# A change to a kernel

A Trainium2 kernel in Tile. Each change is traced through the code before it is run; then its result is given, and at the end why.

## The inputs

From the reference program:

~~~python
D_MODEL = 1024
BATCH = 1
SEQ = 2048
DEPTH = 1
HEAD_DIM = 64
DIFF_WIDTH = D_MODEL // 2
N_DIFF_HEADS = DIFF_WIDTH // (2 * HEAD_DIM)
SB_WIDTH = D_MODEL - DIFF_WIDTH
N_SB_HEADS = SB_WIDTH // HEAD_DIM
MIX_WIDTH = DIFF_WIDTH + SB_WIDTH
D_FF = 4 * D_MODEL
Q_BLOCK = 128
EPS = 1e-6
LAMBDA_STD = 0.1
kernel_name = "hymba_diffattn_stickbreaking_sqrelu"
_first_inputs = setup_inputs
_narrow_inputs = setup_inputs
_drawn_inputs = setup_inputs
def setup_inputs(seed: int = 0) -> dict:
    key = jax.random.key(seed)
    ks = jax.random.split(key, 14)
    f32 = jnp.float32
    n = jax.random.normal
    return {
        "x": n(ks[0], (BATCH, SEQ, D_MODEL), f32),
        "attn_norm": 1.0 + 0.02 * n(ks[1], (DEPTH, D_MODEL), f32),
        "w_in": n(ks[2], (DEPTH, D_MODEL, 3 * MIX_WIDTH), f32) * D_MODEL ** -0.5,
        "lambda_q1": LAMBDA_STD * n(ks[3], (DEPTH, HEAD_DIM), f32),
        "lambda_k1": LAMBDA_STD * n(ks[4], (DEPTH, HEAD_DIM), f32),
        "lambda_q2": LAMBDA_STD * n(ks[5], (DEPTH, HEAD_DIM), f32),
        "lambda_k2": LAMBDA_STD * n(ks[6], (DEPTH, HEAD_DIM), f32),
        "diff_subln": 1.0 + 0.02 * n(ks[7], (DEPTH, 2 * HEAD_DIM), f32),
        "sb_subln": 1.0 + 0.02 * n(ks[8], (DEPTH, HEAD_DIM), f32),
        "w_out": n(ks[9], (DEPTH, MIX_WIDTH, D_MODEL), f32) * MIX_WIDTH ** -0.5,
        "mlp_norm": 1.0 + 0.02 * n(ks[10], (DEPTH, D_MODEL), f32),
        "w_up": n(ks[11], (DEPTH, D_MODEL, D_FF), f32) * D_MODEL ** -0.5,
        "w_down": n(ks[12], (DEPTH, D_FF, D_MODEL), f32) * D_FF ** -0.5,
        "final_norm": 1.0 + 0.02 * n(ks[13], (D_MODEL,), f32),
    }
def setup_inputs(seed=0):
    import zlib
    import numpy as np
    out = dict(_first_inputs(seed))
    spreads = {}
    factors = {'lambda_q1': 4.452,
     'lambda_k1': 3.228,
     'lambda_q2': 8.0,
     'diff_subln': 5.945,
     'sb_subln': 5.279,
     'mlp_norm': 3.765,
     'final_norm': 2.734}
    for name, (base, spread) in spreads.items():
        noise = np.random.default_rng([zlib.crc32(name.encode()), seed]).standard_normal(out[name].shape)
        drawn = base * np.exp(spread * noise) if base else spread * noise
        out[name] = __import__('jax').numpy.asarray(drawn.astype(out[name].dtype))
    for name, factor in factors.items():
        out[name] = (out[name] * factor).astype(out[name].dtype)
    return out
def setup_inputs(seed=0):
    out = dict(_narrow_inputs(seed))
    wider = {'lambda_q2': 12.0, 'diff_subln': 4.01, 'sb_subln': 4.01, 'final_norm': 3.07}
    for name, times in wider.items():
        mean = out[name].mean()
        out[name] = (mean + times * (out[name] - mean)).astype(out[name].dtype)
    return out
def setup_inputs(seed=0):
    import zlib
    import numpy as np
    out = dict(_drawn_inputs(seed))
    spreads = {}
    factors = {'lambda_q2': 8.0}
    for name, (base, spread) in spreads.items():
        noise = np.random.default_rng([zlib.crc32(name.encode()), seed]).standard_normal(out[name].shape)
        drawn = base * np.exp(spread * noise) if base else spread * noise
        out[name] = __import__('jax').numpy.asarray(drawn.astype(out[name].dtype))
    for name, factor in factors.items():
        out[name] = (out[name] * factor).astype(out[name].dtype)
    return out
~~~

## The kernel

This version passes the check below.

~~~python
import math
from contextlib import ExitStack
import concourse.bass as bass
import concourse.tile as tile
from concourse import mybir
from concourse._compat import with_exitstack
F32 = mybir.dt.float32
F32R = mybir.dt.float32r
BF16 = mybir.dt.bfloat16
ACTF = mybir.ActivationFunctionType
ALU = mybir.AluOpType
AX = mybir.AxisListType
PSUM = bass.MemoryType.PSUM
DRAM = bass.MemoryType.DRAM
P = 128
S = 2048
D = 1024
DFF = 4096
HD = 64
NB = 4
BW = 512
NQ = BW // P
KD = D // P
EPS = 1e-6
LAM_INIT = 0.8 - 0.6 * math.exp(-0.3 * 0)
NDIFF = 4
NSB = 8
@with_exitstack
def layer_kernel(ctx: ExitStack, tc: tile.TileContext, a: dict, out: bass.AP):
    nc = tc.nc
    vec, act, pool, pe, sp = nc.vector, nc.scalar, nc.gpsimd, nc.tensor, nc.sync
    const = ctx.enter_context(tc.tile_pool(name="const", bufs=1))
    dram = ctx.enter_context(tc.tile_pool(name="scratch", bufs=1, space=DRAM))
    psp = ctx.enter_context(tc.tile_pool(name="psp", bufs=2, space=PSUM))
    xp = ctx.enter_context(tc.tile_pool(name="xp", bufs=1))
    wp = ctx.enter_context(tc.tile_pool(name="wp", bufs=1))
    tiny = ctx.enter_context(tc.tile_pool(name="tiny", bufs=4))
    def dma(out, in_):
        f = [x.bitcast(F32) if x.dtype == F32R else x for x in (out, in_)]
        sp.dma_start(out=f[0], in_=f[1])
    def ps(tag, bufs=2):
        return psp.tile([P, BW], F32, tag=tag, name=tag, bufs=bufs)
    tmp_ctx = ExitStack()
    tmp_ = tmp_ctx.enter_context(tc.tile_pool(name="setup", bufs=1))
    ident = const.tile([P, P], F32, name="ident")
    dma(ident, a["ident"])
    maskf = tmp_.tile([P, P], F32, name="maskf")
    dma(maskf, a["mask"])
    offs = const.tile([P, NDIFF, NB], F32, name="offs")
    dma(offs, a["offs"])
    g_diff0 = const.tile([P, 1], F32, name="g_diff0")
    dma(g_diff0, a["diff_subln"].rearrange("o p -> p o"))
    g_sb = const.tile([P, 1], F32, name="g_sb")
    for i in range(2):
        dma(g_sb[i * HD:(i + 1) * HD], a["sb_subln"].rearrange("o p -> p o"))
    lqk = tmp_.tile([P, 4, HD], F32, name="lqk")
    for i, n in enumerate(("lambda_q1", "lambda_k1", "lambda_q2", "lambda_k2")):
        dma(lqk[:, i], a[n].to_broadcast([P, HD]))
    rows0 = tmp_.tile([2 * (NDIFF + 1), BW], F32, name="rows0")
    dma(rows0, a["rows"].rearrange("h r q -> (h r) q"))
    identb = const.tile([P, P], BF16, name="identb")
    vec.tensor_copy(out=identb, in_=ident)
    mask = const.tile([P, P], BF16, name="mask")
    vec.tensor_copy(out=mask, in_=maskf)
    ones2 = const.tile([P, 2], F32, name="ones2")
    pool.memset(ones2, 1.0)
    oneh = const.tile([P, 2], F32, name="oneh")
    pool.memset(oneh, 0.0)
    pool.memset(oneh[0:HD, 0:1], 1.0)
    pool.memset(oneh[HD:P, 1:2], 1.0)
    mhalf = const.tile([P, 1], F32, name="mhalf")
    pool.memset(mhalf, -0.5)
    g_diff = const.tile([P, 1], F32, name="g_diff")
    vec.tensor_scalar(out=g_diff, in0=g_diff0, scalar1=1.0 - LAM_INIT, scalar2=None, op0=ALU.mult)
    lprod = tmp_.tile([P, 2, HD], F32, name="lprod")
    lsum = const.tile([P, 2], F32, name="lsum")
    vec.tensor_tensor(out=lprod, in0=lqk[:, 0::2], in1=lqk[:, 1::2], op=ALU.mult)
    vec.tensor_reduce(out=lsum, in_=lprod, axis=AX.X, op=ALU.add)
    lexp = const.tile([P, 2], F32, name="lexp")
    act.activation(out=lexp, in_=lsum, func=ACTF.Exp)
    neglam = const.tile([P, 1], F32, name="neglam")
    vec.tensor_tensor(out=neglam, in0=lexp[:, 1:2], in1=lexp[:, 0:1], op=ALU.subtract)
    vec.tensor_scalar(out=neglam, in0=neglam, scalar1=-LAM_INIT, scalar2=None, op0=ALU.add)
    rowsr = tmp_.tile([2 * (NDIFF + 1), BW], F32R, name="rowsr")
    vec.tensor_copy(out=rowsr, in_=rows0)
    d_rows = dram.tile([NDIFF + 1, 2, BW], F32R, name="d_rows")
    dma(d_rows.rearrange("h r q -> (h r) q"), rowsr)
    tmp_ctx.close()
    def dt(name, shape, dtype=F32R):
        return dram.tile(shape, dtype, name=name)
    d_qk = {}
    for nm, nh in (("dq", 8), ("dk", 8), ("sq", 8), ("sk", 8)):
        for h in range(nh):
            for b in range(NB):
                d_qk[nm, h, b] = dt(f"d_{nm}{h}_{b}", [P, BW])
    d_dv = [dt(f"d_dv{b}", [NQ, P, NDIFF * 2 * P]) for b in range(NB)]
    d_sv = [dt(f"d_sv{b}", [NQ, P, NSB * 2 * HD]) for b in range(NB)]
    d_mx = {(b, g, i): dt(f"d_mx{b}_{g}_{i}", [P, BW]) for b in range(NB) for g in range(KD) for i in range(2)}
    d_h = {(b, i): dt(f"d_h{b}_{i}", [P, D], F32) for b in range(NB) for i in range(NQ)}
    def hi_pool(out, in_):
        pool.tensor_scalar(out=out, in0=in_, scalar1=1.0, scalar2=0.0, op0=ALU.mult, op1=ALU.add)
    def split_w(src, hi_eng, lo_eng):
        raw = wp.tile([P, D], F32, tag="wr", name="wr", bufs=2)
        dma(raw, src)
        wh = wp.tile([P, D], F32R, tag="wh", name="wh", bufs=4)
        wl = wp.tile([P, D], F32R, tag="wl", name="wl", bufs=4)
        if hi_eng == "act":
            act.activation(out=wh, in_=raw, func=ACTF.Copy)
        elif hi_eng == "vec":
            vec.tensor_copy(out=wh, in_=raw)
        else:
            hi_pool(wh, raw)
        eng = vec if lo_eng == "vec" else pool
        eng.tensor_tensor(out=wl, in0=raw, in1=wh.bitcast(F32), op=ALU.subtract)
        return wh, wl
    def rstd_of(ss, n, width, st):
        v = tiny.tile([P, 8], F32, tag=f"rv{st}", name="rv")
        vec.tensor_scalar(out=v[:, :width], in0=ss, scalar1=1.0 / n, scalar2=EPS, op0=ALU.mult, op1=ALU.add)
        r = tiny.tile([P, 8], F32, tag=f"rr{st}", name="rr")
        pool.tensor_tensor(out=r[:, :width], in0=v[:, :width], in1=mhalf.to_broadcast([P, width]), op=ALU.pow)
        return r
    def gain_row(pl, name):
        g = pl.tile([P, D], F32, name=f"g_{name}")
        src = a[name] if len(a[name].shape) == 2 else a[name].rearrange("(o d) -> o d", o=1)
        dma(g, src.to_broadcast([P, D]))
        return g
    def tmp4k(dtype=F32):
        return xp.tile([P, D], dtype, tag="tmp", name="tmp", bufs=2)
    def norm_T(load, gain, th, tl):
        for i in range(NQ):
            x = load(i)
            y = tmp4k()
            ss = tiny.tile([P, 1], F32, tag="ss", name="ss")
            act.activation(out=y, in_=x, func=ACTF.Square, accum_out=ss)
            r = rstd_of(ss, D, 1, "x")
            vec.scalar_tensor_tensor(out=y, in0=x, scalar=r[:, 0:1], in1=gain, op0=ALU.mult, op1=ALU.mult)
            for kh in range(KD // 4):
                t = ps("d")
                for k in range(4):
                    pe.transpose(out=t[:, k * P:(k + 1) * P], in_=y[:, (4 * kh + k) * P:(4 * kh + k + 1) * P],
                                 identity=ident)
                tt = t.rearrange("p (k s) -> p k s", k=4)
                hi = th[:, 4 * kh:4 * kh + 4, i * P:(i + 1) * P]
                act.activation(out=hi, in_=tt, func=ACTF.Copy)
                vec.tensor_tensor(out=tl[:, 4 * kh:4 * kh + 4, i * P:(i + 1) * P], in0=tt, in1=hi.bitcast(F32),
                                  op=ALU.subtract)
    def x_halves():
        return (qp.tile([P, KD, BW], F32R, tag="xh", name="xh", bufs=1),
                qp.tile([P, KD, BW], F32R, tag="xl", name="xl", bufs=1))
    def load_x(b):
        def f(i):
            t = xp.tile([P, D], F32, tag="x", name="x", bufs=2)
            dma(t, a["x"][b * BW + i * P:b * BW + (i + 1) * P, :])
            return t
        return f
    def emit_qkv(b):
        xh, xl = x_halves()
        norm_T(load_x(b), g_attn, xh, xl)
        for e in (list(range(4)) + list(range(4, 8)) + [-1] + list(range(12, 16)) + list(range(16, 20)) + [-2]):
            if e < 0:
                emit_v(b, xh, xl, e == -1)
                continue
            wh, wl = split_w(a["w_qk"][e], "pool", "pool")
            d = ps("d")
            n = 0
            for k in range(KD):
                for w, x in ((wh, xh), (wh, xl), (wl, xh)):
                    pe.matmul(out=d, lhsT=w[:, k * P:(k + 1) * P], rhs=x[:, k], start=n == 0, stop=n == 3 * KD - 1)
                    n += 1
            nm = ("dq", "dk", None, "sq", "sk")[e // 4]
            scale = 0.125 if nm in ("dq", "sq") else 1.0
            hi = qp.tile([P, BW], F32R, tag="eh", name="eh", bufs=2)
            lo = qp.tile([P, BW], F32R, tag="el", name="el", bufs=2)
            act.activation(out=hi, in_=d, func=ACTF.Copy, scale=scale)
            vec.scalar_tensor_tensor(out=lo, in0=d, scalar=scale, in1=hi.bitcast(F32),
                                     op0=ALU.mult, op1=ALU.subtract)
            for j in range(2):
                t = d_qk[nm, 2 * (e % 4) + j, b]
                dma(t[0:HD], hi[j * HD:(j + 1) * HD])
                dma(t[HD:P], lo[j * HD:(j + 1) * HD])
    def emit_v(b, xh, xl, diff):
        ws = [split_w(a["w_v"][0 if diff else 1, kk], "pool", "pool") for kk in range(4)]
        for i in range(NQ):
            d = ps("d")
            n = 0
            for k in range(KD):
                wh, wl = ws[k // 2]
                c = slice((k % 2) * BW, (k % 2 + 1) * BW)
                for x, w in ((xh, wh), (xl, wh), (xh, wl)):
                    pe.matmul(out=d, lhsT=x[:, k, i * P:(i + 1) * P], rhs=w[:, c], start=n == 0, stop=n == 3 * KD - 1)
                    n += 1
            nh, w = (NDIFF, P) if diff else (NSB, HD)
            v = tmp4k(F32R)
            vv = v.rearrange("p (h t e) -> p h t e", h=nh, t=2)
            dd = d.rearrange("p (h e) -> p h e", h=nh)
            act.activation(out=vv[:, :, 0], in_=dd, func=ACTF.Copy)
            vec.tensor_tensor(out=vv[:, :, 1], in0=dd, in1=vv[:, :, 0].bitcast(F32), op=ALU.subtract)
            dma((d_dv if diff else d_sv)[b][i], v)
    E_BUFS = 18
    def etile():
        return ap_.tile([P, BW], F32, tag="e", name="e", bufs=E_BUFS)
    def fin():
        return ap_.tile([P, BW], F32, tag="fin", name="fin", bufs=4)
    def halves_of(t, w):
        hT = ap_.tile([P, BW], F32R, tag="hT", name="hT", bufs=3)
        lT = ap_.tile([P, BW], F32R, tag="lT", name="lT", bufs=3)
        act.activation(out=hT[:, :w], in_=t[:, :w], func=ACTF.Copy)
        vec.tensor_tensor(out=lT[:, :w], in0=t[:, :w], in1=hT[:, :w].bitcast(F32), op=ALU.subtract)
        return hT, lT
    def head_norm(o, sq, onesel, nh, n, gain, b, grp):
        st = ps("pt")
        for i in range(NQ):
            pe.matmul(out=st[:, 2 * i:2 * i + 2], lhsT=sq[:, i * P:(i + 1) * P], rhs=onesel, start=True, stop=True)
        r = rstd_of(st[:, 0:2 * NQ], n, 2 * NQ, "h")
        rb = fin().rearrange("p (i h e) -> p i h e", i=NQ, h=2)
        vec.tensor_copy(out=rb, in_=r.rearrange("p (i h o) -> p i h o", h=2, o=1).to_broadcast([P, NQ, 2, HD]))
        rt = ps("pt")
        for i in range(NQ):
            pe.transpose(out=rt[:, i * P:(i + 1) * P], in_=rb[:, i].rearrange("p h e -> p (h e)"), identity=ident)
        vec.scalar_tensor_tensor(out=o, in0=o, scalar=gain, in1=rt, op0=ALU.mult, op1=ALU.mult)
        hi = ap_.tile([P, BW], F32R, tag="mh", name="mh", bufs=1)
        lo = ap_.tile([P, BW], F32R, tag="ml", name="ml", bufs=1)
        hi_pool(hi, o)
        pool.tensor_tensor(out=lo, in0=o, in1=hi.bitcast(F32), op=ALU.subtract)
        dma(d_mx[b, grp, 0], hi)
        dma(d_mx[b, grp, 1], lo)
    def emit_diff(h, b):
        nch = NB - b
        qa, qb = [], []
        for m in range(2):
            src = d_qk["dq", 2 * h + m, b]
            t = ap_.tile([P, BW], F32R, tag=f"qa{m}", name=f"qa{m}", bufs=2)
            dma(t[0:HD], src[0:HD])
            dma(t[HD:P], src[0:HD])
            qa.append(t)
            t = ap_.tile([P, BW], F32R, tag=f"qb{m}", name=f"qb{m}", bufs=2)
            dma(t[0:HD], src[HD:P])
            dma(t[HD:HD + 2], d_rows[h])
            qb.append(t)
        def load_k(c):
            ks = []
            for m in range(2):
                src = d_qk["dk", 2 * h + m, c]
                ka = ap_.tile([P, BW], F32R, tag=f"ka{m}", name=f"ka{m}", bufs=2)
                dma(ka, src)
                kb = ap_.tile([P, BW], F32R, tag=f"kb{m}", name=f"kb{m}", bufs=2)
                dma(kb[0:HD], src[0:HD])
                dma(kb[HD:HD + 2], d_rows[NDIFF])
                ks.append((ka, kb))
            return ks
        def load_v(c):
            t = ap_.tile([P, NQ, 2 * P], F32R, tag="v", name="vd", bufs=2)
            dma(t, d_dv[c][:, :, h * 2 * P:(h + 1) * 2 * P].rearrange("i p e -> p i e"))
            return t
        o = ps("o", 1)
        for g in range(NQ // 2):
            negm = tiny.tile([P, 2, 2, NB], F32, tag="negm", name="negm", bufs=2)
            l = tiny.tile([P, 2, 2, NB], F32, tag="l", name="l", bufs=2)
            e = {}
            for cc in range(nch):
                ks = load_k(b + cc)
                for i2 in range(2):
                    i = 2 * g + i2
                    c0 = i * P if cc == 0 else 0
                    for m in range(2):
                        s = ps("s", 3)
                        qs = slice(i * P, (i + 1) * P)
                        ka, kb = ks[m]
                        pe.matmul(out=s[:, c0:], lhsT=qb[m][0:HD + 2, qs], rhs=kb[0:HD + 2, c0:], start=True, stop=False)
                        pe.matmul(out=s[:, c0:], lhsT=qa[m][:, qs], rhs=ka[:, c0:], start=False, stop=cc > 0)
                        if cc == 0:
                            pe.matmul(out=s[:, c0:c0 + P], lhsT=identb, rhs=mask, start=False, stop=True)
                        nm = negm[:, i2, m, cc:cc + 1]
                        vec.tensor_reduce(out=nm, in_=s[:, c0:], axis=AX.X, op=ALU.max, negate=True)
                        t = etile()
                        act.activation(out=t[:, c0:], in_=s[:, c0:], func=ACTF.Exp, bias=nm,
                                       accum_out=l[:, i2, m, cc:cc + 1])
                        e[cc, i2, m] = t
            gam = tiny.tile([P, 2, 2, NB], F32, tag="gam", name="gam", bufs=2)
            rl = tiny.tile([P, 2, 2, 1], F32, tag="rl", name="rl", bufs=2)
            if nch > 1:
                nm = negm[:, :, :, 0:nch].rearrange("p i m c -> p (i m) c")
                ll = l[:, :, :, 0:nch].rearrange("p i m c -> p (i m) c")
                gg = gam[:, :, :, 0:nch].rearrange("p i m c -> p (i m) c")
                rr = rl.rearrange("p i m c -> p (i m) c")
                mm = tiny.tile([P, 4, 1], F32, tag="mm", name="mm", bufs=2)
                vec.tensor_tensor(out=nm, in0=nm, in1=offs[:, h:h + 1, 0:nch].to_broadcast([P, 4, nch]), op=ALU.add)
                vec.tensor_reduce(out=mm[:, :, 0], in_=nm, axis=AX.X, op=ALU.min)
                vec.tensor_tensor(out=nm, in0=nm, in1=mm.to_broadcast([P, 4, nch]), op=ALU.subtract)
                act.activation(out=gg, in_=nm, func=ACTF.Exp, scale=-1.0)
                vec.tensor_tensor(out=ll, in0=ll, in1=gg, op=ALU.mult)
                vec.tensor_reduce(out=rr[:, :, 0], in_=ll, axis=AX.X, op=ALU.add)
                vec.reciprocal(out=rl, in_=rl)
                vec.tensor_scalar(out=rl[:, :, 1], in0=rl[:, :, 1], scalar1=neglam, scalar2=None, op0=ALU.mult)
                vec.tensor_tensor(out=gg, in0=gg, in1=rr.to_broadcast([P, 4, nch]), op=ALU.mult)
            else:
                vec.reciprocal(out=gam[:, :, :, 0], in_=l[:, :, :, 0])
                vec.tensor_scalar(out=gam[:, :, 1, 0], in0=gam[:, :, 1, 0], scalar1=neglam, scalar2=None, op0=ALU.mult)
            first = True
            for cc in range(nch):
                vt = load_v(b + cc)
                for i2 in range(2):
                    c0 = (2 * g + i2) * P if cc == 0 else 0
                    p1, p2 = e[cc, i2, 0], e[cc, i2, 1]
                    pool.tensor_scalar(out=p2[:, c0:], in0=p2[:, c0:], scalar1=gam[:, i2, 1, cc:cc + 1], scalar2=0.0,
                                       op0=ALU.mult, op1=ALU.add)
                    vec.scalar_tensor_tensor(out=p1[:, c0:], in0=p1[:, c0:], scalar=gam[:, i2, 0, cc:cc + 1],
                                             in1=p2[:, c0:], op0=ALU.mult, op1=ALU.add)
                for kp in (1, 0):
                    see = [(kt, 2 if cc > 0 else min(2, kt - 2 * g + 1)) for kt in (2 * kp + 1, 2 * kp)]
                    see = [(kt, n) for kt, n in see if n > 0]
                    if not see:
                        continue
                    t = ps("pt")
                    w = 0
                    for kt, n in see:
                        for i2 in range(n):
                            pe.transpose(out=t[:, w:w + P], in_=e[cc, i2, 0][:, kt * P:(kt + 1) * P], identity=ident)
                            w += P
                    hT, lT = halves_of(t, w)
                    w = 0
                    for kt, n in see:
                        dst = o[:, g * 2 * P:g * 2 * P + n * P]
                        last = cc == nch - 1 and kp == 0 and kt == see[-1][0] or (cc == 0 and nch == 1 and kt == 2 * g)
                        for j, (vs, pt) in enumerate(((0, hT), (P, hT), (0, lT))):
                            pe.matmul(out=dst, lhsT=vt[:, kt, vs:vs + P], rhs=pt[:, w:w + n * P],
                                      start=first, stop=last and j == 2)
                            first = False
                        w += n * P
        osb = fin()
        act.activation(out=osb, in_=o, func=ACTF.Copy)
        sq = fin()
        act.activation(out=sq, in_=o, func=ACTF.Square)
        head_norm(osb, sq, ones2, 1, P, g_diff, b, h)
    def emit_sb(h, b, osb):
        nch = NB - b
        src = d_qk["sq", h, b]
        qa = ap_.tile([P, BW], F32R, tag=f"qa{h % 2}", name="sqa", bufs=2)
        qb = ap_.tile([P, BW], F32R, tag=f"qb{h % 2}", name="sqb", bufs=2)
        for j in range(2):
            dma(qa[j * HD:(j + 1) * HD], src[0:HD])
            dma(qb[j * HD:(j + 1) * HD], src[HD:P])
        o = ps("o", 1)
        rprev = [None] * NQ
        for cc in range(nch):
            ka = ap_.tile([P, BW], F32R, tag=f"ka{h % 2}", name="ska", bufs=2)
            dma(ka, d_qk["sk", h, b + cc])
            vt = ap_.tile([P, NQ, P], F32R, tag="v", name="vs", bufs=2)
            dma(vt, d_sv[b + cc][:, :, h * P:(h + 1) * P].rearrange("i p e -> p i e"))
            w = []
            for i in range(NQ):
                c0 = i * P if cc == 0 else 0
                qs = slice(i * P, (i + 1) * P)
                s = ps("s", 3)
                pe.matmul(out=s[:, c0:], lhsT=qa[:, qs], rhs=ka[:, c0:], start=True, stop=False)
                pe.matmul(out=s[:, c0:], lhsT=qb[:, qs], rhs=ka[:, c0:], start=False, stop=True)
                t = etile()
                act.activation(out=t[:, c0:], in_=s[:, c0:], func=ACTF.Tanh, scale=0.5)
                pool.tensor_scalar(out=t[:, c0:], in0=t[:, c0:], scalar1=-0.5, scalar2=0.5, op0=ALU.mult, op1=ALU.add)
                if cc == 0:
                    pool.affine_select(out=t[:, c0:c0 + P], in_=t[:, c0:c0 + P], pattern=[[1, P]],
                                       compare_op=ALU.is_gt, fill=1.0, base=0, channel_multiplier=-1)
                r = etile()
                last = rprev[i][:, BW - 1:BW] if cc else 1.0
                vec.tensor_tensor_scan(out=r[:, c0:], data0=t[:, c0:], data1=t[:, c0:], initial=last,
                                       op0=ALU.mult, op1=ALU.bypass)
                eng = pool if i % 2 else vec
                eng.tensor_tensor(out=t[:, c0 + 1:], in0=r[:, c0:BW - 1], in1=r[:, c0 + 1:], op=ALU.subtract)
                if cc:
                    pool.tensor_tensor(out=t[:, 0:1], in0=last, in1=r[:, 0:1], op=ALU.subtract)
                else:
                    pool.tensor_scalar(out=t[:, c0:c0 + 1], in0=r[:, c0:c0 + 1], scalar1=-1.0, scalar2=1.0,
                                       op0=ALU.mult, op1=ALU.add)
                rprev[i] = r
                w.append(t)
            for kt in reversed(range(NQ)):
                n = kt + 1 if cc == 0 else NQ
                t = ps("pt")
                for i in range(n):
                    pe.transpose(out=t[:, i * P:(i + 1) * P], in_=w[i][:, kt * P:(kt + 1) * P], identity=ident)
                hT, lT = halves_of(t, n * P)
                for j, pt in enumerate((hT, lT)):
                    pe.matmul(out=o[:, :n * P], lhsT=vt[:, kt], rhs=pt[:, :n * P],
                              start=cc == 0 and kt == NQ - 1 and j == 0, stop=cc == nch - 1 and kt == 0 and j == 1)
        lo = fin()
        act.activation(out=lo[0:HD], in_=o[HD:P], func=ACTF.Copy)
        r0 = (h % 2) * HD
        vec.tensor_tensor(out=osb[r0:r0 + HD], in0=o[0:HD], in1=lo[0:HD], op=ALU.add)
    def emit_attention(b):
        for h in range(NDIFF):
            emit_diff(h, b)
        for hp in range(NSB // 2):
            osb = fin()
            emit_sb(2 * hp, b, osb)
            emit_sb(2 * hp + 1, b, osb)
            sq = fin()
            act.activation(out=sq, in_=osb, func=ACTF.Square)
            head_norm(osb, sq, oneh, 2, HD, g_sb, b, NDIFF + hp)
    def emit_out(b):
        xh, xl = x_halves()
        for k in range(KD):
            dma(xh[:, k], d_mx[b, k, 0])
            dma(xl[:, k], d_mx[b, k, 1])
        for dh in range(2):
            ws = [split_w(a["w_out"][dh, kk], "pool", "pool") for kk in range(4)]
            for i in range(NQ):
                d = ps("d")
                n = 0
                for k in range(KD):
                    wh, wl = ws[k // 2]
                    c = slice((k % 2) * BW, (k % 2 + 1) * BW)
                    for x, w in ((xh, wh), (xl, wh), (xh, wl)):
                        pe.matmul(out=d, lhsT=x[:, k, i * P:(i + 1) * P], rhs=w[:, c],
                                  start=n == 0, stop=n == 3 * KD - 1)
                        n += 1
                x = tmp4k()[:, :BW]
                r0 = b * BW + i * P
                dma(x, a["x"][r0:r0 + P, dh * BW:(dh + 1) * BW])
                vec.tensor_tensor(out=x, in0=x, in1=d, op=ALU.add)
                dma(d_h[b, i][:, dh * BW:(dh + 1) * BW], x)
    with tc.tile_pool(name="qkv", bufs=1) as qp, tc.tile_pool(name="attn", bufs=2) as ap_:
        g_attn = gain_row(ap_, "attn_norm")
        for b in (3, 2, 1, 0):
            emit_qkv(b)
            emit_attention(b)
        for b in (3, 2, 1, 0):
            emit_out(b)
    G = 2
    def emit_mlp(bs):
        nb = len(bs)
        xs, accs = [], []
        for b in bs:
            acc = []
            def load(i):
                t = mp.tile([P, D], F32, tag="acc", name="acc", bufs=8)
                dma(t, d_h[b, i])
                acc.append(t)
                return t
            th = mp.tile([P, KD, BW], F32R, tag="mxh", name="mxh", bufs=2)
            tl = mp.tile([P, KD, BW], F32R, tag="mxl", name="mxl", bufs=2)
            norm_T(load, g_mlp, th, tl)
            xs.append((th, tl))
            accs.append(acc)
        for f0 in range(0, DFF // P, G):
            us, wd = {}, {}
            for f in range(f0, f0 + G):
                wh, wl = split_w(a["w_up"][f], "act", "pool")
                for j in range(nb):
                    th, tl = xs[j]
                    z = ps("d")
                    n = 0
                    for k in range(KD):
                        for w, x in ((wh, th), (wh, tl), (wl, th)):
                            pe.matmul(out=z, lhsT=w[:, k * P:(k + 1) * P], rhs=x[:, k], start=n == 0, stop=n == 3 * KD - 1)
                            n += 1
                    r = mp.tile([P, BW], F32, tag="r", name="ur", bufs=2)
                    act.activation(out=r, in_=z, func=ACTF.Relu)
                    u = mp.tile([P, BW], F32, tag="u", name="u", bufs=2)
                    vec.tensor_tensor(out=u, in0=r, in1=z, op=ALU.mult)
                    uh = mp.tile([P, BW], F32R, tag="uh", name="uh", bufs=nb * G + 2)
                    ul = mp.tile([P, BW], F32R, tag="ul", name="ul", bufs=nb * G + 2)
                    act.activation(out=uh, in_=u, func=ACTF.Copy)
                    vec.tensor_tensor(out=ul, in0=u, in1=uh.bitcast(F32), op=ALU.subtract)
                    us[f, j] = uh, ul
                wd[f] = split_w(a["w_down"][f], "act", "pool")
            for j in range(nb):
                for i in range(NQ):
                    for dh in range(2):
                        y = ps("s", 3) if (i * 2 + dh) % 2 else ps("pt")
                        n = 0
                        for f in range(f0, f0 + G):
                            uh, ul = us[f, j]
                            wh, wl = wd[f]
                            c = slice(dh * BW, (dh + 1) * BW)
                            for u, w in ((uh, wh), (ul, wh), (uh, wl)):
                                pe.matmul(out=y, lhsT=u[:, i * P:(i + 1) * P], rhs=w[:, c],
                                          start=n == 0, stop=n == 3 * G - 1)
                                n += 1
                        t = accs[j][i][:, dh * BW:(dh + 1) * BW]
                        vec.tensor_tensor(out=t, in0=t, in1=y, op=ALU.add)
        for j, b in enumerate(bs):
            for i in range(NQ):
                t = accs[j][i]
                y = tmp4k()
                ss = tiny.tile([P, 1], F32, tag="ss", name="ss")
                act.activation(out=y, in_=t, func=ACTF.Square, accum_out=ss)
                r = rstd_of(ss, D, 1, "x")
                vec.scalar_tensor_tensor(out=y, in0=t, scalar=r[:, 0:1], in1=g_fin, op0=ALU.mult, op1=ALU.mult)
                r0 = b * BW + i * P
                dma(out[r0:r0 + P, :], y)
    with tc.tile_pool(name="mlp", bufs=2) as mp:
        g_mlp = gain_row(mp, "mlp_norm")
        g_fin = gain_row(mp, "final_norm")
        emit_mlp((3, 2))
        emit_mlp((1, 0))
def kernel(**inputs):
    import numpy as np
    import concourse.bacc as bacc
    from concourse.bass_utils import run_bass_kernel_spmd
    def c(v):
        return np.ascontiguousarray(v)
    g = {k: np.asarray(v) for k, v in inputs.items()}
    w_in = g["w_in"][0]
    f32 = np.float32
    q = np.arange(BW, dtype=f32)
    rows = np.zeros((NDIFF + 1, 2, BW), f32)
    offs = np.zeros((P, NDIFF, NB), f32)
    for h in range(NDIFF):
        slope = 2.0 ** (-8.0 * (h + 1) / NDIFF)
        rows[h, 0] = slope * q
        rows[h, 1] = -slope
        offs[:, h] = slope * BW * np.arange(NB)
    rows[NDIFF, 0] = 1.0
    rows[NDIFF, 1] = q
    arrays = {
        "x": c(g["x"][0, ::-1]),
        "w_qk": c(w_in.reshape(KD, P, 24, P).transpose(2, 1, 0, 3).reshape(24, P, D)),
        "w_v": c(np.stack([w_in[:, 1024:1536], w_in[:, 2560:3072]]).reshape(2, 4, 2, P, BW)
                 .transpose(0, 1, 3, 2, 4).reshape(2, 4, P, D)),
        "w_out": c(g["w_out"][0].reshape(4, 2, P, 2, BW).transpose(3, 0, 2, 1, 4).reshape(2, 4, P, D)),
        "w_up": c(g["w_up"][0].reshape(KD, P, DFF // P, P).transpose(2, 1, 0, 3).reshape(DFF // P, P, D)),
        "w_down": c(g["w_down"][0].reshape(DFF // P, P, D)),
        "ident": np.eye(P, dtype=f32),
        "mask": np.where(np.arange(P)[None, :] < np.arange(P)[:, None], f32(-1e30), f32(0)).astype(f32),
        "offs": offs,
        "rows": rows,
    }
    for n in ("attn_norm", "lambda_q1", "lambda_k1", "lambda_q2", "lambda_k2", "diff_subln", "sb_subln",
              "mlp_norm", "final_norm"):
        arrays[n] = c(g[n])
    nc = bacc.Bacc("TRN2", target_bir_lowering=False, num_devices=1)
    aps = {k: nc.dram_tensor(k, v.shape, mybir.dt.from_np(v.dtype), kind="ExternalInput").ap()
           for k, v in arrays.items()}
    out = nc.dram_tensor("out", (S, D), F32, kind="ExternalOutput").ap()
    with tile.TileContext(nc) as tc:
        layer_kernel(tc, aps, out)
    r = run_bass_kernel_spmd(nc, [arrays], core_ids=[0])
    return c(np.asarray(r.results[0]["out"])[::-1]).reshape(1, S, D)
~~~

## The check

Each version is built for the chip and then run in the instruction-level simulator with its race detector on. The run must end, and the outputs must be finite and agree with the reference within bounds. A version can fail by a data race, a semaphore race, a deadlock, NaN or inf, wrong values, a read of memory that it has not written, or a refusal by the build. The simulator fills memory that was never written with NaN and refuses most reads of bytes that still belong to an earlier tile. Tile gives a tile its slot at its first write; tiles of one tag take their slots in the order in which the code first writes them, while other ready work may be reordered; a deadlock over slots is found when the kernel is built. The race detector takes semaphore waits and drains, with what follows from them, as order. Queue order serves between TensorE's matmuls and transposes, except in the row-tile case below; on another engine it does not order a compute instruction's write after an earlier compute instruction's read, whatever the distance. It also counts as data races, when nothing orders them, two engines on one PSUM bank and 32-partition quadrant, reads included; two matmuls from different row tiles of one tiling mode into one bank and quadrant; and two Pool instructions in which different Q7 cores both read or both write the same 16 partitions, the cores being counted from each operand's start partition. A wait on an engine's compute instruction covers its earlier compute instructions. Most reads of SBUF or PSUM bytes last written under another tensor's name are refused, padding included.

## Change 1, to the kernel above

~~~diff
--- before.py
+++ after.py
@@ -99,34 +99,47 @@
     d_h = {(b, i): dt(f"d_h{b}_{i}", [P, D], F32) for b in range(NB) for i in range(NQ)}
     def hi_pool(out, in_):
         pool.tensor_scalar(out=out, in0=in_, scalar1=1.0, scalar2=0.0, op0=ALU.mult, op1=ALU.add)
-    def split_w(src, hi_eng, lo_eng):
-        raw = wp.tile([P, D], F32, tag="wr", name="wr", bufs=2)
+    def split_w(src, hi_eng="pool", lo_eng="pool"):
+        raw = xp.tile([P, D], F32, tag="x", name="wr", bufs=3)
         dma(raw, src)
         wh = wp.tile([P, D], F32R, tag="wh", name="wh", bufs=4)
         wl = wp.tile([P, D], F32R, tag="wl", name="wl", bufs=4)
         if hi_eng == "act":
             act.activation(out=wh, in_=raw, func=ACTF.Copy)
-        elif hi_eng == "vec":
-            vec.tensor_copy(out=wh, in_=raw)
         else:
             hi_pool(wh, raw)
         eng = vec if lo_eng == "vec" else pool
         eng.tensor_tensor(out=wl, in0=raw, in1=wh.bitcast(F32), op=ALU.subtract)
         return wh, wl
+    kept = {}
+    def keep_w(key, src, hi_eng="pool", lo_eng="pool", keep=True):
+        if key in kept:
+            wh = wp.tile([P, D], F32R, tag="wh", name="wh", bufs=4)
+            wl = wp.tile([P, D], F32R, tag="wl", name="wl", bufs=4)
+            dma(wh, kept[key][0])
+            dma(wl, kept[key][1])
+            return wh, wl
+        w = split_w(src, hi_eng, lo_eng)
+        if keep:
+            kept[key] = [dt(f"d_w{len(kept)}_{i}", [P, D]) for i in range(2)]
+            for i in range(2):
+                dma(kept[key][i], w[i])
+        return w
     def rstd_of(ss, n, width, st):
         v = tiny.tile([P, 8], F32, tag=f"rv{st}", name="rv")
         vec.tensor_scalar(out=v[:, :width], in0=ss, scalar1=1.0 / n, scalar2=EPS, op0=ALU.mult, op1=ALU.add)
         r = tiny.tile([P, 8], F32, tag=f"rr{st}", name="rr")
         pool.tensor_tensor(out=r[:, :width], in0=v[:, :width], in1=mhalf.to_broadcast([P, width]), op=ALU.pow)
         return r
-    def gain_row(pl, name):
-        g = pl.tile([P, D], F32, name=f"g_{name}")
+    def gain_row(name):
+        g = xp.tile([P, D], F32, tag="x", name="gain", bufs=3)
         src = a[name] if len(a[name].shape) == 2 else a[name].rearrange("(o d) -> o d", o=1)
         dma(g, src.to_broadcast([P, D]))
         return g
     def tmp4k(dtype=F32):
         return xp.tile([P, D], dtype, tag="tmp", name="tmp", bufs=2)
-    def norm_T(load, gain, th, tl):
+    def norm_T(load, gname, th, tl):
+        gain = gain_row(gname)
         for i in range(NQ):
             x = load(i)
             y = tmp4k()
@@ -149,18 +162,18 @@
                 qp.tile([P, KD, BW], F32R, tag="xl", name="xl", bufs=1))
     def load_x(b):
         def f(i):
-            t = xp.tile([P, D], F32, tag="x", name="x", bufs=2)
+            t = xp.tile([P, D], F32, tag="x", name="x", bufs=3)
             dma(t, a["x"][b * BW + i * P:b * BW + (i + 1) * P, :])
             return t
         return f
     def emit_qkv(b):
         xh, xl = x_halves()
-        norm_T(load_x(b), g_attn, xh, xl)
+        norm_T(load_x(b), "attn_norm", xh, xl)
         for e in (list(range(4)) + list(range(4, 8)) + [-1] + list(range(12, 16)) + list(range(16, 20)) + [-2]):
             if e < 0:
                 emit_v(b, xh, xl, e == -1)
                 continue
-            wh, wl = split_w(a["w_qk"][e], "pool", "pool")
+            wh, wl = keep_w(("qk", e), a["w_qk"][e], keep=b == 2)
             d = ps("d")
             n = 0
             for k in range(KD):
@@ -169,8 +182,8 @@
                     n += 1
             nm = ("dq", "dk", None, "sq", "sk")[e // 4]
             scale = 0.125 if nm in ("dq", "sq") else 1.0
-            hi = qp.tile([P, BW], F32R, tag="eh", name="eh", bufs=2)
-            lo = qp.tile([P, BW], F32R, tag="el", name="el", bufs=2)
+            hi = qp.tile([P, BW], F32R, tag="eh", name="eh", bufs=1)
+            lo = qp.tile([P, BW], F32R, tag="el", name="el", bufs=1)
             act.activation(out=hi, in_=d, func=ACTF.Copy, scale=scale)
             vec.scalar_tensor_tensor(out=lo, in0=d, scalar=scale, in1=hi.bitcast(F32),
                                      op0=ALU.mult, op1=ALU.subtract)
@@ -179,7 +192,7 @@
                 dma(t[0:HD], hi[j * HD:(j + 1) * HD])
                 dma(t[HD:P], lo[j * HD:(j + 1) * HD])
     def emit_v(b, xh, xl, diff):
-        ws = [split_w(a["w_v"][0 if diff else 1, kk], "pool", "pool") for kk in range(4)]
+        ws = [keep_w(("v", diff, kk), a["w_v"][0 if diff else 1, kk], keep=b == 2) for kk in range(4)]
         for i in range(NQ):
             d = ps("d")
             n = 0
@@ -196,12 +209,9 @@
             act.activation(out=vv[:, :, 0], in_=dd, func=ACTF.Copy)
             vec.tensor_tensor(out=vv[:, :, 1], in0=dd, in1=vv[:, :, 0].bitcast(F32), op=ALU.subtract)
             dma((d_dv if diff else d_sv)[b][i], v)
-    E_BUFS = 18
-    def etile():
-        return ap_.tile([P, BW], F32, tag="e", name="e", bufs=E_BUFS)
-    def fin():
-        return ap_.tile([P, BW], F32, tag="fin", name="fin", bufs=4)
-    def halves_of(t, w):
+    def fin(dtype=F32):
+        return ap_.tile([P, BW], dtype, tag="fin", name="fin", bufs=4)
+    def halves_of(t, w, st):
         hT = ap_.tile([P, BW], F32R, tag="hT", name="hT", bufs=3)
         lT = ap_.tile([P, BW], F32R, tag="lT", name="lT", bufs=3)
         act.activation(out=hT[:, :w], in_=t[:, :w], func=ACTF.Copy)
@@ -218,22 +228,23 @@
         for i in range(NQ):
             pe.transpose(out=rt[:, i * P:(i + 1) * P], in_=rb[:, i].rearrange("p h e -> p (h e)"), identity=ident)
         vec.scalar_tensor_tensor(out=o, in0=o, scalar=gain, in1=rt, op0=ALU.mult, op1=ALU.mult)
-        hi = ap_.tile([P, BW], F32R, tag="mh", name="mh", bufs=1)
-        lo = ap_.tile([P, BW], F32R, tag="ml", name="ml", bufs=1)
+        hi, lo = fin(F32R), fin(F32R)
         hi_pool(hi, o)
         pool.tensor_tensor(out=lo, in0=o, in1=hi.bitcast(F32), op=ALU.subtract)
         dma(d_mx[b, grp, 0], hi)
         dma(d_mx[b, grp, 1], lo)
     def emit_diff(h, b):
         nch = NB - b
+        def etile():
+            return ap_.tile([P, BW], F32, tag="e", name="e", bufs=16)
         qa, qb = [], []
         for m in range(2):
             src = d_qk["dq", 2 * h + m, b]
-            t = ap_.tile([P, BW], F32R, tag=f"qa{m}", name=f"qa{m}", bufs=2)
+            t = ap_.tile([P, BW], F32R, tag=f"qa{m}", name=f"qa{m}", bufs=1)
             dma(t[0:HD], src[0:HD])
             dma(t[HD:P], src[0:HD])
             qa.append(t)
-            t = ap_.tile([P, BW], F32R, tag=f"qb{m}", name=f"qb{m}", bufs=2)
+            t = ap_.tile([P, BW], F32R, tag=f"qb{m}", name=f"qb{m}", bufs=1)
             dma(t[0:HD], src[HD:P])
             dma(t[HD:HD + 2], d_rows[h])
             qb.append(t)
@@ -248,11 +259,11 @@
                 dma(kb[HD:HD + 2], d_rows[NDIFF])
                 ks.append((ka, kb))
             return ks
-        def load_v(c):
-            t = ap_.tile([P, NQ, 2 * P], F32R, tag="v", name="vd", bufs=2)
-            dma(t, d_dv[c][:, :, h * 2 * P:(h + 1) * 2 * P].rearrange("i p e -> p i e"))
+        def load_v(c, kp):
+            t = ap_.tile([P, 2, 2 * P], F32R, tag="v", name="vd", bufs=3)
+            dma(t, d_dv[c][2 * kp:2 * kp + 2, :, h * 2 * P:(h + 1) * 2 * P].rearrange("i p e -> p i e"))
             return t
-        o = ps("o", 1)
+        o = ps("od", 1)
         for g in range(NQ // 2):
             negm = tiny.tile([P, 2, 2, NB], F32, tag="negm", name="negm", bufs=2)
             l = tiny.tile([P, 2, 2, NB], F32, tag="l", name="l", bufs=2)
@@ -263,7 +274,7 @@
                     i = 2 * g + i2
                     c0 = i * P if cc == 0 else 0
                     for m in range(2):
-                        s = ps("s", 3)
+                        s = ps("s")
                         qs = slice(i * P, (i + 1) * P)
                         ka, kb = ks[m]
                         pe.matmul(out=s[:, c0:], lhsT=qb[m][0:HD + 2, qs], rhs=kb[0:HD + 2, c0:], start=True, stop=False)
@@ -276,6 +287,7 @@
                         act.activation(out=t[:, c0:], in_=s[:, c0:], func=ACTF.Exp, bias=nm,
                                        accum_out=l[:, i2, m, cc:cc + 1])
                         e[cc, i2, m] = t
+                        yield
             gam = tiny.tile([P, 2, 2, NB], F32, tag="gam", name="gam", bufs=2)
             rl = tiny.tile([P, 2, 2, 1], F32, tag="rl", name="rl", bufs=2)
             if nch > 1:
@@ -298,7 +310,6 @@
                 vec.tensor_scalar(out=gam[:, :, 1, 0], in0=gam[:, :, 1, 0], scalar1=neglam, scalar2=None, op0=ALU.mult)
             first = True
             for cc in range(nch):
-                vt = load_v(b + cc)
                 for i2 in range(2):
                     c0 = (2 * g + i2) * P if cc == 0 else 0
                     p1, p2 = e[cc, i2, 0], e[cc, i2, 1]
@@ -311,19 +322,21 @@
                     see = [(kt, n) for kt, n in see if n > 0]
                     if not see:
                         continue
+                    vt = load_v(b + cc, kp)
                     t = ps("pt")
                     w = 0
                     for kt, n in see:
                         for i2 in range(n):
                             pe.transpose(out=t[:, w:w + P], in_=e[cc, i2, 0][:, kt * P:(kt + 1) * P], identity=ident)
                             w += P
-                    hT, lT = halves_of(t, w)
+                    hT, lT = halves_of(t, w, "d")
+                    yield
                     w = 0
                     for kt, n in see:
                         dst = o[:, g * 2 * P:g * 2 * P + n * P]
                         last = cc == nch - 1 and kp == 0 and kt == see[-1][0] or (cc == 0 and nch == 1 and kt == 2 * g)
                         for j, (vs, pt) in enumerate(((0, hT), (P, hT), (0, lT))):
-                            pe.matmul(out=dst, lhsT=vt[:, kt, vs:vs + P], rhs=pt[:, w:w + n * P],
+                            pe.matmul(out=dst, lhsT=vt[:, kt - 2 * kp, vs:vs + P], rhs=pt[:, w:w + n * P],
                                       start=first, stop=last and j == 2)
                             first = False
                         w += n * P
@@ -334,24 +347,26 @@
         head_norm(osb, sq, ones2, 1, P, g_diff, b, h)
     def emit_sb(h, b, osb):
         nch = NB - b
+        def etile():
+            return ap_.tile([P, BW], F32, tag="se", name="se", bufs=8)
         src = d_qk["sq", h, b]
-        qa = ap_.tile([P, BW], F32R, tag=f"qa{h % 2}", name="sqa", bufs=2)
-        qb = ap_.tile([P, BW], F32R, tag=f"qb{h % 2}", name="sqb", bufs=2)
+        qa = ap_.tile([P, BW], F32R, tag="sqa", name="sqa", bufs=1)
+        qb = ap_.tile([P, BW], F32R, tag="sqb", name="sqb", bufs=1)
         for j in range(2):
             dma(qa[j * HD:(j + 1) * HD], src[0:HD])
             dma(qb[j * HD:(j + 1) * HD], src[HD:P])
-        o = ps("o", 1)
-        rprev = [None] * NQ
+        o = ps("os", 1)
+        left = [None] * NQ
         for cc in range(nch):
-            ka = ap_.tile([P, BW], F32R, tag=f"ka{h % 2}", name="ska", bufs=2)
+            ka = ap_.tile([P, BW], F32R, tag="ska", name="ska", bufs=2)
             dma(ka, d_qk["sk", h, b + cc])
-            vt = ap_.tile([P, NQ, P], F32R, tag="v", name="vs", bufs=2)
+            vt = ap_.tile([P, NQ, P], F32R, tag="sv", name="vs", bufs=2)
             dma(vt, d_sv[b + cc][:, :, h * P:(h + 1) * P].rearrange("i p e -> p i e"))
             w = []
             for i in range(NQ):
                 c0 = i * P if cc == 0 else 0
                 qs = slice(i * P, (i + 1) * P)
-                s = ps("s", 3)
+                s = ps("s")
                 pe.matmul(out=s[:, c0:], lhsT=qa[:, qs], rhs=ka[:, c0:], start=True, stop=False)
                 pe.matmul(out=s[:, c0:], lhsT=qb[:, qs], rhs=ka[:, c0:], start=False, stop=True)
                 t = etile()
@@ -361,7 +376,7 @@
                     pool.affine_select(out=t[:, c0:c0 + P], in_=t[:, c0:c0 + P], pattern=[[1, P]],
                                        compare_op=ALU.is_gt, fill=1.0, base=0, channel_multiplier=-1)
                 r = etile()
-                last = rprev[i][:, BW - 1:BW] if cc else 1.0
+                last = left[i] if cc else 1.0
                 vec.tensor_tensor_scan(out=r[:, c0:], data0=t[:, c0:], data1=t[:, c0:], initial=last,
                                        op0=ALU.mult, op1=ALU.bypass)
                 eng = pool if i % 2 else vec
@@ -371,14 +386,19 @@
                 else:
                     pool.tensor_scalar(out=t[:, c0:c0 + 1], in0=r[:, c0:c0 + 1], scalar1=-1.0, scalar2=1.0,
                                        op0=ALU.mult, op1=ALU.add)
-                rprev[i] = r
+                if cc < nch - 1:
+                    left[i] = tiny.tile([P, 1], F32, tag="left", name="left", bufs=8)
+                    pool.tensor_scalar(out=left[i], in0=r[:, BW - 1:BW], scalar1=1.0, scalar2=0.0,
+                                       op0=ALU.mult, op1=ALU.add)
                 w.append(t)
+                yield
             for kt in reversed(range(NQ)):
                 n = kt + 1 if cc == 0 else NQ
                 t = ps("pt")
                 for i in range(n):
                     pe.transpose(out=t[:, i * P:(i + 1) * P], in_=w[i][:, kt * P:(kt + 1) * P], identity=ident)
-                hT, lT = halves_of(t, n * P)
+                hT, lT = halves_of(t, n * P, "s")
+                yield
                 for j, pt in enumerate((hT, lT)):
                     pe.matmul(out=o[:, :n * P], lhsT=vt[:, kt], rhs=pt[:, :n * P],
                               start=cc == 0 and kt == NQ - 1 and j == 0, stop=cc == nch - 1 and kt == 0 and j == 1)
@@ -387,22 +407,31 @@
         r0 = (h % 2) * HD
         vec.tensor_tensor(out=osb[r0:r0 + HD], in0=o[0:HD], in1=lo[0:HD], op=ALU.add)
     def emit_attention(b):
-        for h in range(NDIFF):
-            emit_diff(h, b)
-        for hp in range(NSB // 2):
-            osb = fin()
-            emit_sb(2 * hp, b, osb)
-            emit_sb(2 * hp + 1, b, osb)
-            sq = fin()
-            act.activation(out=sq, in_=osb, func=ACTF.Square)
-            head_norm(osb, sq, oneh, 2, HD, g_sb, b, NDIFF + hp)
+        def diff():
+            for h in range(NDIFF):
+                yield from emit_diff(h, b)
+        def sticks():
+            for hp in range(NSB // 2):
+                osb = ap_.tile([P, BW], F32, tag="osb", name="osb", bufs=1)
+                yield from emit_sb(2 * hp, b, osb)
+                yield from emit_sb(2 * hp + 1, b, osb)
+                sq = fin()
+                act.activation(out=sq, in_=osb, func=ACTF.Square)
+                head_norm(osb, sq, oneh, 2, HD, g_sb, b, NDIFF + hp)
+        n = NB - b
+        todo = [[diff(), 0, NDIFF * (2 * 8 * n + 2 * 2 * n)], [sticks(), 0, NSB * (4 * n + 4 * n)]]
+        while todo:
+            s_ = min(todo, key=lambda t: t[1] / t[2])
+            s_[1] += 1
+            if next(s_[0], 0) is not None:
+                todo.remove(s_)
     def emit_out(b):
         xh, xl = x_halves()
         for k in range(KD):
             dma(xh[:, k], d_mx[b, k, 0])
             dma(xl[:, k], d_mx[b, k, 1])
         for dh in range(2):
-            ws = [split_w(a["w_out"][dh, kk], "pool", "pool") for kk in range(4)]
+            ws = [keep_w(("out", dh, kk), a["w_out"][dh, kk]) for kk in range(4)]
             for i in range(NQ):
                 d = ps("d")
                 n = 0
@@ -419,7 +448,6 @@
                 vec.tensor_tensor(out=x, in0=x, in1=d, op=ALU.add)
                 dma(d_h[b, i][:, dh * BW:(dh + 1) * BW], x)
     with tc.tile_pool(name="qkv", bufs=1) as qp, tc.tile_pool(name="attn", bufs=2) as ap_:
-        g_attn = gain_row(ap_, "attn_norm")
         for b in (3, 2, 1, 0):
             emit_qkv(b)
             emit_attention(b)
@@ -432,14 +460,17 @@
         for b in bs:
             acc = []
             def load(i):
+                t = xp.tile([P, D], F32, tag="x", name="x", bufs=3)
+                dma(t, d_h[b, i])
+                return t
+            th = mp.tile([P, KD, BW], F32R, tag="mxh", name="mxh", bufs=2)
+            tl = mp.tile([P, KD, BW], F32R, tag="mxl", name="mxl", bufs=2)
+            norm_T(load, "mlp_norm", th, tl)
+            xs.append((th, tl))
+            for i in range(NQ):
                 t = mp.tile([P, D], F32, tag="acc", name="acc", bufs=8)
                 dma(t, d_h[b, i])
                 acc.append(t)
-                return t
-            th = mp.tile([P, KD, BW], F32R, tag="mxh", name="mxh", bufs=2)
-            tl = mp.tile([P, KD, BW], F32R, tag="mxl", name="mxl", bufs=2)
-            norm_T(load, g_mlp, th, tl)
-            xs.append((th, tl))
             accs.append(acc)
         for f0 in range(0, DFF // P, G):
             us, wd = {}, {}
@@ -466,7 +497,7 @@
             for j in range(nb):
                 for i in range(NQ):
                     for dh in range(2):
-                        y = ps("s", 3) if (i * 2 + dh) % 2 else ps("pt")
+                        y = ps("s") if (i * 2 + dh) % 2 else ps("pt")
                         n = 0
                         for f in range(f0, f0 + G):
                             uh, ul = us[f, j]
@@ -478,6 +509,7 @@
                                 n += 1
                         t = accs[j][i][:, dh * BW:(dh + 1) * BW]
                         vec.tensor_tensor(out=t, in0=t, in1=y, op=ALU.add)
+        g_fin = gain_row("final_norm")
         for j, b in enumerate(bs):
             for i in range(NQ):
                 t = accs[j][i]
@@ -489,8 +521,6 @@
                 r0 = b * BW + i * P
                 dma(out[r0:r0 + P, :], y)
     with tc.tile_pool(name="mlp", bufs=2) as mp:
-        g_mlp = gain_row(mp, "mlp_norm")
-        g_fin = gain_row(mp, "final_norm")
         emit_mlp((3, 2))
         emit_mlp((1, 0))
 def kernel(**inputs):
~~~

### Trace

1. The diff, in order.
- `split_w`: `raw` moves from `wp` tag "wr" (2) to `xp` tag "x" (3); the "vec" branch of `hi_eng` goes.
- `keep_w`: new DRAM tiles `d_w{n}_{i}`; it reloads through tags "wh" and "wl".
- `gain_row`: gains move to tag "x", loaded per `norm_T`; `g_attn`, `g_mlp` and the early `g_fin` go.
- `load_x`: tag "x", 3 slots. `emit_qkv` and `emit_v` call `keep_w` with `keep=b == 2`; "eh" and "el" drop to 1 slot.
- `fin` takes a dtype and serves `hi`, `lo` of `head_norm`; `halves_of` gains an unused `st`.
- `emit_diff`: a generator; "e" 16, "qa*" and "qb*" 1, half-size "v" 3, PSUM "od" 1, "s" 2.
- `emit_sb`: a generator; own tags "se" 8, "sqa", "sqb", "ska", "sv", PSUM "os"; `left` in `tiny` replaces `rprev`.
- `emit_attention`: interleaves both generators; "osb" 1.
- `emit_out` uses `keep_w`. `emit_mlp` loads "x" tiles for the norm and reloads "acc"; "s" 2; `g_fin` is loaded late.

2. PSUM banks. "d" 2, "pt" 2, "s" 2, "od" 1, "os" 1 make 8. Each tile is [128, 512] fp32, 2 KiB, one bank. The Trainium skill gives 8 banks per partition, so it fits exactly. `emit_mlp` uses only "d", "s", "pt" with the same counts.

3. SBUF during attention, KiB per partition. `xp`: x 12, tmp 8. `wp`: 32. `qkv`: 32 + 4. `attn`: fin 8, hT/lT 12, e 32, qa/qb 8, ka/kb 16, v 6, se 16, sqa/sqb 4, ska 4, sv 4, osb 2, which is 112. Sum: 20 + 32 + 36 + 112 = 200 KiB = 204800 bytes.
 `const` holds about 1400 bytes (ident 512, identb and mask 512, offs 64, small ones padded to 32). `tiny`: rv/rr 512, ss 128, negm, l and gam 384, rl and mm 128, left 256, about 1400. The total is near 207600, under the usable figure of about 212,800. The old version also summed to 200 KiB in its large pools. MLP: 20 + 32 + 32 + 64 + 8 + 24 is 180 KiB. Space closes.

4. Slot question for tag "x" (3): can a gain held through `norm_T` starve the x tiles? In code order the gain is written first, then x(0). x(0) has its last reader, `scalar_tensor_tensor`, before x(1) is written. At most 2 tiles are live with 3 slots. After `norm_T` only one `raw` is live at a time, since `wl` is its last reader. `g_fin` comes after all `raw` tiles of the group. If live tiles in code order never exceed the slots, the earliest unscheduled instruction can always take one. It closes.

5. "wh"/"wl" (4): `emit_v` and `emit_out` hold four pairs, written before any use; the next pair comes after the last matmul in code order. For b=2 the save `dma(kept[key][i], w[i])` is another reader, which precedes that too. In the MLP at G=2 the order is up0, down0, up1, down1: four at most.

6. `keep_w` contents. Block order is 3, 2, 1, 0. At b=3 no key exists and `keep` is false, so it splits. At b=2 it splits and saves; at b=1 and 0 the key is found. `f"d_w{len(kept)}_{i}"` is evaluated before the assignment to `kept[key]`, so names run 0 to 31, two tiles each, all distinct. Keys ("qk", e), ("v", diff, kk), ("out", dh, kk) do not collide. `emit_out` saves at b=3 and reloads after. Writes and reads of a DRAM tile pass under one name, both as F32 through the bitcast in `dma`, so the already rounded F32R bits return unchanged. The Trainium skill warns that two DMAs are not ordered by their queue, so the reload needs a semaphore wait; Tile tracks the accesses of the DRAM tile and emits it.

7. The scheduler in `emit_attention`. `next(s_[0], 0)` gives None for a `yield` and 0 at exhaustion, so an ended generator is removed. The divisors are 80n and 64n, never zero. The diff generator yields fewer than 80n times, which affects balance only. Both generators end before `emit_out`.

8. "e" (16): at b=0, nch=4, one g holds 4·2·2 = 16 tiles. Their last readers, the transposes for m=0 and `vec.scalar_tensor_tensor` for m=1, precede the next g's first `etile()` in code order. Exactly 16 live with 16 slots: no seventeenth is asked for, because "se" is now separate. At b=3 only 4 are used. It closes.

9. "se" (8): trip i=0 writes t0 and r0; r0's last reader is the copy into `left`. At i=3 live tiles are t0..t3 and r3, five. The next cc starts after all transposes. This closes because `left`, rather than `rprev`, carries the product.

10. `left`: at cc=0, `pool.tensor_scalar(out=left[i], in0=r[:, BW - 1:BW], ...)`; column 511 is written by the scan for each c0 (0, 128, 256, 384). At cc=1 the scan and `pool.tensor_tensor(out=t[:, 0:1], in0=last, ...)` read the old tile before a new one replaces the list entry. Four older tiles plus one at most, 8 slots. At cc = nch-1 none is written or needed. x·1+0 in fp32 keeps the value. Operands are SBUF [128,1], legal for Pool, and a [P,1] tile serves as scalar as `gain` does. All start at partition 0, so each Q7 core keeps its own 16 partitions.

11. "fin" (4) holds five tiles in a diff tail: `osb`, `sq`, `rb`, `hi`, `lo`. Is the fifth stuck? `sq` ends at the `st` matmuls and `rb` at the transposes into `rt`, both before `lo` is written. Live then: osb, hi, lo. No `yield` falls inside this tail or inside the `lo = fin()` tail of `emit_sb`, so the streams do not hold "fin" together. In `emit_sb`, `lo` is written and read only in [0:64].

12. "osb" (1): the first head writes rows 0:64, the second 64:128, then `head_norm` reads all. The next pair's first write comes later in code order. "qa*", "qb*", "sqa", "sqb" with one slot close likewise: old readers precede the next head's loads.

13. "hT"/"lT" (3) and "pt" (2) are shared across yields. `t` of "pt" is fully read by `halves_of` before the `yield`. Each generator then holds one hT and one lT, so two live plus none new until its own matmuls: at most 2 of 3.

14. Accumulation. Can interleaving let one start clear another's bits? The Trainium skill says a starting matmul clears the whole bank in its quadrants. Diff accumulates in "od", sticks in "os", scores and transposes elsewhere, so no open group shares a bank. In "od", g=0 is complete before g=1's start, and cleared bits leave the data. Rows are 66 or 128 of contraction and no small row tiles enter.

15. `load_v(c, kp)`: the slice [2, P, 256] is rearranged to [128, 2, 256], equal to the tile. `kt - 2 * kp` is 1 or 0. For g=1, cc=0, kp=0, `see` is empty and `continue` precedes the load. "v" has one live tile.

16. MLP: `load` fills "x" from `d_h[b, i]`; "acc" is loaded separately from the same tile, 4 per block, 8 slots. The second group's loads wait for the final norm of the first, which is earlier in code order. "mxh" holds two blocks. "eh"/"el" at one slot only serialise.

17. Weighing. No fault was found. The riskiest new accesses are the shared "fin" slots and the exactly full "e" tag under interleaving; `sq` ending before `rb` closes the first, and the separate "se" `etile()` closes the second. The values are the same arithmetic. The forecast is that the version passes.

Verdict before the run: it passes the check (chance of passing: 88 in 100).

### Result

The version passed the check.

## Why change 1 passed

A near version deadlocked:

~~~text
DeadlockException: Deadlock detected!
Tile qa0_8932 (needed by I-8933, InstDMACopy from kernel.py::40) is waiting for a slot of tag 'qa0' (without tag= or offset=, a tile's tag is its name) of pool 'attn' (bufs=1); all of that tag's slots are held by qa0_8099.
Tile qb0_8935 (needed by I-8936, InstDMACopy from kernel.py::40) is waiting for a slot of tag 'qb0' (without tag= or offset=, a tile's tag is its name) of pool 'attn' (bufs=1); all of that tag's slots are held by qb0_8102.
[cut]
~~~

From that version to this one:

~~~diff
--- before.py
+++ after.py
@@ -357,5 +357,5 @@
             dma(qb[j * HD:(j + 1) * HD], src[HD:P])
         o = ps("os", 1)
-        rprev = [None] * NQ
+        left = [None] * NQ
         for cc in range(nch):
             ka = ap_.tile([P, BW], F32R, tag="ska", name="ska", bufs=2)
@@ -377,5 +377,5 @@
                                        compare_op=ALU.is_gt, fill=1.0, base=0, channel_multiplier=-1)
                 r = etile()
-                last = rprev[i][:, BW - 1:BW] if cc else 1.0
+                last = left[i] if cc else 1.0
                 vec.tensor_tensor_scan(out=r[:, c0:], data0=t[:, c0:], data1=t[:, c0:], initial=last,
                                        op0=ALU.mult, op1=ALU.bypass)
@@ -387,5 +387,8 @@
                     pool.tensor_scalar(out=t[:, c0:c0 + 1], in0=r[:, c0:c0 + 1], scalar1=-1.0, scalar2=1.0,
                                        op0=ALU.mult, op1=ALU.add)
-                rprev[i] = r
+                if cc < nch - 1:
+                    left[i] = tiny.tile([P, 1], F32, tag="left", name="left", bufs=8)
+                    pool.tensor_scalar(out=left[i], in0=r[:, BW - 1:BW], scalar1=1.0, scalar2=0.0,
+                                       op0=ALU.mult, op1=ALU.add)
                 w.append(t)
                 yield
~~~

The deciding new spot is tag "se", 8 slots for both `t` and `r` in `emit_sb`. With `left`, the last reader of each `r` before the last chunk is the copy `pool.tensor_scalar(out=left[i], in0=r[:, BW - 1:BW], ...)` in its own trip. At i=3 the live tiles are t0 to t3 and r3: five of eight.

The near version kept `rprev[i] = r`, so four old `r` tiles lived into the next chunk. Where a third chunk follows, at cc=1, i=3, before the last scan, the four new `t`, the three new `r` and the old r3 fill all eight slots. The scan must write a ninth tile, the new r3, while reading the old r3 as `initial=last`. The old slot cannot be freed first. At b=3 `nch` is 1, and at b=2 it is 2, where the new `r` tiles of cc=1 have no reader in a later chunk; so this first arises at b=1.

The visible message names `qa0` and `qb0`, not "se". Those one-slot tags are likely held because an earlier diff head is stuck behind the stick stream on shared tags such as "pt", "hT" or "s"; the rest is cut. The deciding rule is in the message: a tile waits while every slot of its tag is held; the ninth tile follows from the code. In the kernel before the change, `rprev` was safe because `E_BUFS = 18` covered nine.

On a chip. No chip run of this version is shown, and a pass in the simulator leaves that open.

The trace in hindsight. Step 9 decided it: five live "se" tiles, and the words "`left`, rather than `rprev`, carries the product". It did not count the nine of the other form. Its words "r0's last reader is the copy into `left`" do not hold in the last chunk, where no copy is made and the last reader is a subtraction in the same trip; the count of five is unchanged.

Step 3 is false in "The old version also summed to 200 KiB in its large pools": the untagged gain tile in `ap_` takes that pool's `bufs=2`, 8 KiB, so the old total is 16 + 40 + 40 + 108 = 204 KiB. The new 200 KiB recounts correctly.

The result settles, for the build and simulator, the doubts over "fin", the exactly full "e", the single-slot q tags and the reloads of saved weights.

To carry over. When a shared slot tag is split and shrunk, count live tiles at the loop-carried trip, including the old tile that the new tile's first write must still read. Copying a carried column into a small tile frees the large slot before the next chunk.
